# A change to a kernel

A Trainium2 kernel in raw Bass. Each change is traced through the code before it is run; then its result is given, and at the end why.

## The inputs

From the reference program:

~~~python
D_MODEL = 2048
BATCH = 1
SEQ = 256
DEPTH = 2
N_MIXERS = 2
N_ATTN_LAYERS = (DEPTH + 1) // 2
N_CONV_LAYERS = DEPTH // 2
HEAD_DIM = 128
N_HEADS = D_MODEL // HEAD_DIM
N_KV_HEADS = 4
N_REP = N_HEADS // N_KV_HEADS
IDX_HEADS = 16
IDX_DIM = 64
TOPK_MAX = 256
Q_BLOCK = 128
CONV_WIDTH = 3
FFN_HIDDEN = int(math.ceil(8 * D_MODEL / 3 / 256) * 256)
ROPE_THETA = 10000.0
RMS_EPS = 1e-6
Q_COLS = N_HEADS * HEAD_DIM
KV_COLS = N_KV_HEADS * HEAD_DIM
QI_COLS = IDX_HEADS * IDX_DIM
ATTN_IN_COLS = Q_COLS + 2 * KV_COLS + QI_COLS + IDX_DIM + IDX_HEADS
ATTN_SPLITS = (Q_COLS, Q_COLS + KV_COLS, Q_COLS + 2 * KV_COLS,
               Q_COLS + 2 * KV_COLS + QI_COLS, Q_COLS + 2 * KV_COLS + QI_COLS + IDX_DIM)
kernel_name = "hybrid_dsa_shortconv_swiglu"
_drawn_inputs = setup_inputs
def setup_inputs(seed: int = 0) -> dict:
    key = jax.random.key(seed)
    ks = jax.random.split(key, 16)
    f32 = jnp.float32
    def w(k, shape, fan_in):
        return jax.random.normal(k, shape, f32) * (fan_in ** -0.5)
    def gain(k, shape):
        return 1.0 + 0.02 * jax.random.normal(k, shape, f32)
    na, nc = N_ATTN_LAYERS, N_CONV_LAYERS
    return {
        "x": jax.random.normal(ks[0], (BATCH, SEQ, D_MODEL), f32),
        "attn_norm": gain(ks[1], (na, D_MODEL)),
        "attn_w_in": w(ks[2], (na, D_MODEL, ATTN_IN_COLS), D_MODEL),
        "attn_q_norm": gain(ks[3], (na, HEAD_DIM)),
        "attn_k_norm": gain(ks[4], (na, HEAD_DIM)),
        "attn_w_out": w(ks[5], (na, N_HEADS * HEAD_DIM, D_MODEL), N_HEADS * HEAD_DIM),
        "conv_norm": gain(ks[6], (nc, D_MODEL)),
        "conv_w_in": w(ks[7], (nc, D_MODEL, 3 * D_MODEL), D_MODEL),
        "conv_w": w(ks[8], (nc, CONV_WIDTH, D_MODEL), CONV_WIDTH),
        "conv_w_out": w(ks[9], (nc, D_MODEL, D_MODEL), D_MODEL),
        "ffn_norm": gain(ks[10], (DEPTH, D_MODEL)),
        "ffn_w_gate": w(ks[11], (DEPTH, D_MODEL, FFN_HIDDEN), D_MODEL),
        "ffn_w_up": w(ks[12], (DEPTH, D_MODEL, FFN_HIDDEN), D_MODEL),
        "ffn_w_down": w(ks[13], (DEPTH, FFN_HIDDEN, D_MODEL), FFN_HIDDEN),
    }
def setup_inputs(seed=0):
    import zlib
    import numpy as np
    out = dict(_drawn_inputs(seed))
    spreads = {}
    factors = {'attn_q_norm': 8.0, 'attn_k_norm': 8.0, 'conv_norm': 2.828, 'ffn_norm': 3.277}
    for name, (base, spread) in spreads.items():
        noise = np.random.default_rng([zlib.crc32(name.encode()), seed]).standard_normal(out[name].shape)
        drawn = base * np.exp(spread * noise) if base else spread * noise
        out[name] = jnp.asarray(drawn.astype(out[name].dtype))
    for name, factor in factors.items():
        out[name] = (out[name] * factor).astype(out[name].dtype)
    return out
~~~

## The kernel

This version passes the check below. Parts that the changes do not touch are left out, as marked.

~~~python
from contextlib import ExitStack
import numpy as np
import concourse.bass as bass
from concourse import mybir
from concourse.alu_op_type import AluOpType as ALU
ACT = mybir.ActivationFunctionType
F32 = mybir.dt.float32
F32R = mybir.dt.float32r
AX_X = mybir.AxisListType.X
P = 128
TOK = 256
D = 2048
KT = D // P
HEADS, KV, REP, HD = 16, 4, 4, 128
IH, ID = 16, 64
F = 5632
FT = F // P
# ... lines 18 to 36 left out
AO_DONE = tuple(S_AO + AO_SLOTS.index((j, FRONT_SLOTS - 1)) + 1 for j in range(4))
AO_NORM = (14, 18, 24)
S_GU0 = S_AO + 4 * 8
S_DN0 = S_GU0 + (FT // 4) * 16
S_CV = S_DN0 + 4 * 22
S_CO = S_CV + 4 * 24
S_GU1 = S_CO + 4 * 8
S_DN1 = S_GU1 + (FT // 4) * 16
S_END = S_DN1 + 4 * 22
BLOCKS = FT // 4
# ... lines 47 to 50 left out
def trunk(nc, x, x_turned, attn_w_in, attn_w_out, conv_w_in, conv_w_out, w_gate, w_up, w_down,
          gains, head_gains, conv_taps, tables_h, tables_i, ident, bounds, out):
    with ExitStack() as ctx:
        def sb(name, shape, dt=F32, stack=ctx):
            return stack.enter_context(nc.sbuf_tensor(name, shape, dt))
# ... lines 56 to 60 left out
        xs = sb("xs", [P, KT, 2 * TOK], F32R)
# ... lines 62 to 122 left out
        hs = sb("hs", [P, FT, 2 * TOK], F32R, stack=whole)
        whole.close()
        tail_part = ExitStack()
        sb("hs_but_last_blocks", [P, FT - 8, 2 * TOK], F32R, stack=tail_part)
        sx = sb("sx", [P, 4, 4, TOK], F32R, stack=tail_part)
        tail_part.close()
        conv_part = ExitStack()
        sb("conv_outputs", [P, KT, 2 * TOK], F32R, stack=conv_part)
# ... lines 131 to 135 left out
        def by_rows(buf):
            return buf[:, :, :].rearrange("p (a b) t -> p a (b t)", a=2)
        act_rows, gate_rows, b_rows, junk_rows = (by_rows(buf) for buf in (total, gated, b_part, square))
        scaled = total
# ... lines 140 to 146 stand in the diff
        warm_rows = pt[:, 0:P]
        x_cols = res[:, :, :].rearrange("p a (k t) -> p (a k) t", t=TOK)
        x_squares = (square, cross, sums, gated)
        swapped, roped, squared = (by_rows(buf) for buf in (cross, sums, square))
# ... lines 151 to 160 left out
        slot_used = sem("slot_used")
# ... lines 162 to 178 left out
        hidden_step = sem("hidden_step")
        mixed_hidden_hi = sem("mixed_hidden_hi")
        mixed_hidden_ready = sem("mixed_hidden_ready")
# ... lines 182 to 239 left out
        conv_mixed_ready = sem("conv_mixed_ready")
# ... lines 241 to 263 left out
        def merged(*steps):
            out = {}
            for part_steps in steps:
                for at, some in part_steps.items():
                    out[at] = out.get(at, []) + some
            return out
        X_SUM_BANK = 4
        FRONT_BANKS = ((0, 1), (2, 3))
        SCORE_HEADS = tuple(tuple((0, h // 2, h % 2) if i == 0 else
                                  (1 + (4 * (i - 1) + h) // 6, (4 * (i - 1) + h) % 6 // 2, h % 2) for h in range(4))
                            for i in range(4))
        INDEX_HEADS = tuple(tuple(12 + h if i == 0 else 4 * (i - 1) + h for h in range(4)) for i in range(4))
# ... lines 276 to 291 left out
        def at_slot(steps, b, count=FRONT_SLOTS):
            return {j: steps[b, j] for j in range(count) if (b, j) in steps}
        def in_ao(steps):
            return {FRONT_SLOTS * (b - len(FRONT)) + j: some for (b, j), some in steps.items() if b >= len(FRONT)}
        ROW_BANKS = ((2, 3), (0, 1))
        P1, P2, P3, P4, P5, P6, P7, P8 = 0, 2, 4, 3, 1, 6, 7, 5
        MIXED_PAIRS = (2, 3, 5, 6)
# ... lines 299 to 324 stand in the diff
        def ffn_evicts(layer, i):
            return LAYER_EVICTS * layer + EVICTS * i
        def down_evicts(layer, u):
# ... lines 328 to 335 stand in the diff
            def load(n, pos, rows_of, width):
                k = rows_of.shape[0] // P
                if not isinstance(n, int) or n >= DEEP:
# ... lines 339 to 344 left out
            def load_x(k0, k1, arrived):
                sp.dma_start(x_cols[:, k0:k1, :], x_turned[:, k0:k1, :]).then_inc(arrived, 16)
# ... lines 347 to 414 left out
        def _(pe):
            def stream_rows(n, banks, tiles, operand, ready=None, place=0, after=None, first_half=None):
                for s in range(tiles // 2):
# ... lines 418 to 433 left out
                    mm.then_inc(slot_used, 1)
# ... lines 435 to 452 left out
            def turn_res(q, j):
                pe.wait_ge(res_added, 4 * (q - 1) + j + 1)
                if q == 2:
                    pe.wait_ge(evicted, down_evicts(0, j // 2) + EVICT_NO[P7])
# ... lines 457 to 465 left out
            def front_slot(b, s):
# ... lines 467 to 482 left out
                mm.then_inc(slot_used, 1)
# ... lines 484 to 505 left out
            def turn_heads(done):
# ... lines 507 to 510 left out
                mm.then_inc(done, 1)
# ... lines 512 to 537 left out
            def outputs(p):
# ... lines 539 to 543 left out
                later = heads(pt, 1)
# ... lines 545 to 550 left out
            def ao_slot(at):
# ... lines 552 to 569 left out
                mm.then_inc(slot_used, 1)
# ... lines 571 to 574 left out
            for p in range(KV):
                at = Q_BLOCK + 1 + p
                steps = merged(steps, {(at, 2): [lambda p=p: turn_q(p)], (at, 3): [lambda p=p: logits(p)],
# ... lines 578 to 584 left out
            steps = merged(in_ao(steps), {AO_NORM[j] + 2: [lambda j=j: turn_res(1, j)] for j in range(3)})
# ... lines 586 to 597 left out
            def conv_x_mixed(kp, s, form):
                return sx[:, CONV_PLACE[kp], form, 0:P], sx[:, CONV_PLACE[kp], form, P:TOK]
            def x_mixed(kp, s, form):
                return sx[:, FORM_PLACE[kp], form, 0:P], sx[:, FORM_PLACE[kp], form, P:TOK]
            def x_mixed_last(kp, s, form):
# ... lines 603 to 612 stand in the diff
            def plain_slot(n, j, kp, side, pairs, operand, bank_free, p3_done=None):
                ends = kp == pairs - 1
                pe.wait_ge(lo_done, n + j + 1)
                for a, bank in enumerate(((P2, P4), (P3, P8))[side]):
                    if kp == 0:
                        bank_free(bank)
# ... lines 619 to 623 left out
                mm.then_inc(slot_used, 1)
            def mixed_pair(n, kp, mixed_pairs, count, operand, mixed_operand, bank_free):
                s = mixed_pairs.index(kp)
                first, last = s == 0, s == len(mixed_pairs) - 1
                k1, k2 = 2 * kp, 2 * kp + 1
                g, u = 2 * kp % RING, (2 * kp + 1) % RING
                if first:
                    for bank in (P1, P5):
                        bank_free(bank)
                pe.wait_ge(lo_done, n + 2 * kp + 1)
                product(P1, half(operand, k1, 0), *half_slot(g, 0), first, last)
                product(P2, half(operand, k2, 0), *half_slot(g, 1), False, False).then_inc(slot_used, 1)
                pe.wait_ge(lo_done, n + 2 * kp + 2)
                product(P3, mixed_operand(kp, s, 2), *half_slot(u, 1), False, False)
                product(P5, mixed_operand(kp, s, 0), *half_slot(u, 0), first, last).then_inc(slot_used, 1)
                if first:
                    bank_free(P6)
                    bank_free(P7)
                pe.wait_ge(t_ready, 2 * (count + s) + 1)
                product(P6, mixed_operand(kp, s, 1), t_hi[:, 2, :], t_lo[:, 2, :], first, last).then_inc(t_used, 1)
                pe.wait_ge(t_ready, 2 * (count + s) + 2)
                product(P4, half(operand, k2, 1), t_hi[:, 1, :], t_lo[:, 1, :], False, False)
                product(P7, mixed_operand(kp, s, 3), t_hi[:, 0, :], t_lo[:, 0, :], first, last).then_inc(t_used, 1)
            def evicted_of_ffn(layer, i, bank):
                if bank == P1:
                    pe.wait_ge(p1_taken, LAYER_UNITS * layer + i + 1)
                else:
                    pe.wait_ge(evicted, ffn_evicts(layer, i) + EVICT_NO[bank])
            def evicted_of_down(layer, u, bank):
                if bank == P1:
                    pe.wait_ge(p1_taken, LAYER_UNITS * layer + BLOCKS + u + 1)
                elif bank in (P5, P6, P7):
                    pe.wait_ge(evicted, down_evicts(layer, u) + EVICT_NO[bank])
# ... lines 657 to 662 left out
            def ffn(layer, first, q):
# ... lines 664 to 670 left out
                def body(i, first_time):
                    n = first + 16 * i
                    def free_later(bank):
                        evicted_of_ffn(layer, i - 1, bank)
                        if bank in (P6, P7):
                            pe.wait_ge(hidden_ready, BLOCKS * layer + i)
                    bank_free = free_at_first if first_time else free_later
                    for kp in range(KT // 2):
                        if first_time and kp % 2 == 0:
                            pe.wait_ge(xs_ready, 4 * q + kp // 2 + 1)
                        if kp in mixed_of(i):
# ... lines 682 to 684 left out
                            mixed_pair(n, kp, mixed_of(i), LAYER_MIXED * layer + FFN_MIXED * i, xs,
                                       x_mixed_last if last else x_mixed, bank_free)
                        else:
                            plain_slot(n, 2 * kp, kp, 0, KT // 2, xs, bank_free)
                            if kp == 1 and first_time:
                                turn_res(q, 3)
                            elif kp == 1:
                                turn_hidden(BLOCKS * layer + i - 1)
                            plain_slot(n, 2 * kp + 1, kp, 1, KT // 2, xs, bank_free)
                body(0, True)
                with pe.Fori(1, BLOCKS - 1) as i:
                    body(i, False)
                body(BLOCKS - 1, False)
            def down(layer, first):
                blocks = BLOCKS * (layer + 1)
                for u in range(2):
                    n = first + FT * u
                    def bank_free(bank):
                        if u:
                            evicted_of_down(layer, 0, bank)
                        else:
                            evicted_of_ffn(layer, BLOCKS - 1, bank)
                        if bank in (P6, P7):
                            if u == 0:
                                pe.wait_ge(hidden_ready, blocks)
                            elif layer == 0:
                                pe.wait_ge(xs_ready, 10)
# ... lines 712 to 725 stand in the diff
                            turn_res(2, j // 2)
            ffn(0, S_GU0, 1)
            down(0, S_DN0)
# ... lines 729 to 735 left out
            for i in range(CONV_UNITS):
                n = S_CV + 24 * i
                def bank_free(bank):
# ... lines 739 to 748 left out
                for kp in range(KT // 2):
                    if i == 0 and kp % 2 == 0:
                        pe.wait_ge(xs_ready, 4 * 2 + kp // 2 + 1)
                    if kp in CONV_PAIRS[i]:
# ... lines 753 to 759 stand in the diff
                        plain_slot(n, 2 * kp + side, kp, side, KT // 2, xs, bank_free)
                    if kp < 2 and i == 0:
                        turn_res(2, 2 + kp)
# ... lines 763 to 765 left out
                stream_rows(n + KT, (B_BANK, B_BANK + 1), KT, xs, after={2: [lambda: turn_z(i)]})
            def y_wait(k):
                if k in (0, KT - 4):
                    pe.wait_ge(y_ready, 4 if k else 3)
            for j in range(4):
                if j == 0:
                    pe.wait_ge(evicted, conv_evicts(CONV_UNITS - 1) + EVICT_NO[P2])
# ... lines 773 to 776 left out
                stream_rows(S_CO + 8 * j, ROW_BANKS[j % 2], KT, hs, None if j else y_wait,
                            after={2: [lambda: turn_res(3, j - 1)]} if j else {1: [lambda: turn_b(3)]})
            ffn(1, S_GU1, 3)
            down(1, S_DN1)
        @block.scalar
        def _(act):
            def split(first, slots, per_loop=0, i=0, at=0, after_first=None):
                for j in range(at, at + slots):
# ... lines 785 to 789 left out
                    if first + j >= RING:
                        act.wait_ge(slot_used, n - (RING - 1))
# ... lines 792 to 804 left out
            def forms_high(q, j):
                done = 4 * (q // 2) + j
                act.wait_ge(res_turned, 4 * (q - 1) + j + 1)
                act.wait_ge(mixed_step, 4 * (FFN_MIXED * (q // 2) + sum(map(len, MIXED_BY_CHUNK[:j]))))
# ... lines 809 to 813 left out
                act.wait_ge(x_scaled, 4 * done + 4)
                nc.scalar.activation(xs[:, 4 * j:4 * j + 4, 0:TOK], scaled[:, :, :], ACT.Copy).then_inc(x_hi, 1)
            def mixed_x_high(q, kp):
                act.wait_ge(mixed_step, 4 * (FFN_MIXED * (q // 2) + MIXED_PAIRS.index(kp) + 1))
                nc.scalar.activation(sx[:, FORM_PLACE[kp], :, 0:P], mixed, ACT.Copy).then_inc(mixed_hi, 1)
# ... lines 819 to 827 left out
            def front_split(b, j):
# ... lines 829 to 831 left out
                if n >= RING:
                    act.wait_ge(slot_used, n - (RING - 1))
# ... lines 834 to 849 left out
            def evict(b):
                act.wait_ge(slot_used, FRONT_SLOTS * (b + 1))
# ... lines 852 to 874 left out
            def head_squares(b, sums_of, done):
                act.wait_ge(front_taken, 2 * b + 2)
                for a in range(2):
                    for h in range(4):
                        cols = slice(HD * h, HD * (h + 1))
                        nc.scalar.activation(squared[:, a, cols], rows[:, a, cols], ACT.Square,
                                             accum_out=sums_of[:, a, h:h + 1]).then_inc(done, 1)
# ... lines 882 to 947 left out
            def norm_steps(q, j):
                steps = {4: [lambda: res_square(q, j)], 6: [lambda: forms_high(q, j)]}
                forms = [lambda kp=kp: mixed_x_high(q, kp) for kp in MIXED_BY_CHUNK[j]]
                steps = merged(steps, {9 if j == 3 else 7: forms})
                return steps if j < 3 else merged(steps, {9: [lambda: take_root(q)]})
            def two_norm_steps(j):
                return {4: [lambda: res_square(2, j)], 5: [lambda: res_high(2, j, FFN_TURN)],
                        6: [lambda: res_square(2, j + 1)], 7: [lambda: res_high(2, j + 1, FFN_TURN)]}
            def take_p1(unit, n, mixed_pairs, count):
                act.wait_ge(slot_used, n + 2 * mixed_pairs[-1] + 1)
                act.wait_ge(t_ready, 2 * (count + len(mixed_pairs)))
                nc.scalar.activation(gate_rows[:, 0, :], ps[:, P1, :], ACT.Copy).then_inc(p1_taken, 1)
# ... lines 960 to 978 left out
            def unit_slots(first, slots, mixed_pairs, count, steps, per_loop=0, i=0, between=None):
                for j in range(slots):
                    s = mixed_pairs.index(j // 2) if j // 2 in mixed_pairs else None
                    split(first, 1, per_loop, i, j, None if s is None or j % 2 == 0 else count + s + 1)
                    if s is not None and j % 2:
                        if s == 0 and between is not None:
                            between()
                        mixed_high(count + s)
                    for step in steps.get(j, ()):
                        step()
            def ffn(layer, first, q):
                def unit_steps(i):
                    unit = LAYER_UNITS * layer + i
                    count = LAYER_MIXED * layer + FFN_MIXED * i
                    return {0: [lambda: take_p1(unit, first + 16 * i, mixed_of(i), count)], 2: [lambda: silu(layer, i, q)]}
                def unit(i, steps, between=None):
                    unit_slots(first, 16, mixed_of(i), LAYER_MIXED * layer + FFN_MIXED * i, steps, 16, i, between)
                def move_forms():
                    act.wait_ge(hid_turned, BLOCKS * layer + last)
                    nc.scalar.activation(moved_forms[:, :, :], f32(sx[:, FORM_PLACE[MOVED], :, :]),
                                         ACT.Copy).then_inc(forms_moved, 1)
                def later_unit(i):
                    def between():
# ... lines 1002 to 1004 left out
                        hidden_high(BLOCKS * layer + i - 1, i - 1)
                    unit(i, unit_steps(i - 1), between)
                last = BLOCKS - 1
                unit(0, merged(norm_steps(q, 3), {15: [lambda: act.wait_ge(rs_ready, q)]}))
                act.preload_act_table(ACT.Silu)
                with act.Fori(1, last) as i:
# ... lines 1011 to 1032 stand in the diff
                for j in range(4):
                    steps_between(first, slots, norm_steps(q, j - 1) if j else before, at=slots * j)
            def moved(steps, by):
                return {at + by: some for at, some in steps.items()}
# ... lines 1037 to 1041 left out
            def conv_forms_high(s, kp):
                act.wait_ge(slot_used, S_CV)
                act.wait_ge(conv_step, 4 * s + 4)
                nc.scalar.activation(sx[:, CONV_PLACE[kp], :, 0:P], mixed_hidden, ACT.Copy).then_inc(conv_mixed_hi, 1)
            def b_take(i):
                act.wait_ge(slot_used, S_CV + 24 * i + 24)
# ... lines 1048 to 1058 left out
                                     ACT.Copy).then_inc(z_copied, 1)
            def y_high(i):
                act.wait_ge(y_done, i + 1)
                nc.scalar.activation(hs[:, 4 * i:4 * i + 4, 0:TOK], y_full[:, :, :], ACT.Copy).then_inc(y_hi, 1)
# ... lines 1063 to 1069 stand in the diff
                    def take(i=i, n=n):
                        take_p1(BLOCKS + 2 + i, n, CONV_PAIRS[i], conv_mixed(i))
                    unit_slots(n, 24, CONV_PAIRS[i], conv_mixed(i),
                               merged(before, {16: [take], 18: [lambda i=i: c_scale(i)], 23: [lambda i=i: z_copy(i)]}))
                    before = b_steps(i)
                return before
            steps_between(S_AO, len(AO_SLOTS), merged(last_head_steps, *(moved(norm_steps(1, j), AO_NORM[j]) for j in range(3))))
            before = ffn(0, S_GU0, 1)
            before = down(0, S_DN0, before)
            before = conv(before)
            project(S_CO, 3, KT, before)
            before = ffn(1, S_GU1, 3)
            down(1, S_DN1, before)
        @block.vector
        def _(dve):
            tt = nc.vector.tensor_tensor
            def split(first, slots, per_loop=0, i=0, at=0):
                for j in range(at, at + slots):
# ... lines 1088 to 1090 left out
                    tt(w_lo[:, p, :], stage[:, stage_at(first + j), :], f32(w_hi[:, p, :]), ALU.subtract).then_inc(lo_done, 1)
# ... lines 1092 to 1096 left out
            def front_split(b, j):
# ... lines 1098 to 1100 left out
                tt(w_lo[:, p, 0:w], stage[:, stage_at(n), 0:w], f32(w_hi[:, p, 0:w]), ALU.subtract).then_inc(lo_done, 1)
# ... lines 1102 to 1111 left out
            def add_squares(to, of, done, squared_by):
                dve.wait_ge(res_squared, squared_by)
                if done:
                    dve.wait_ge(squares_added, done)
# ... lines 1116 to 1140 left out
            def mix_x(q, kp):
                s, j = MIXED_PAIRS.index(kp), kp // 2
                if j == 3:
                    dve.wait_ge(t_ready, 2 * (LAYER_MIXED * (q // 2) + 2))
# ... lines 1145 to 1152 left out
                tt(mixed[:, 1, :], mixed[:, 0, :], a11, ALU.subtract).then_inc(mixed_step, 1)
                dve.wait_ge(mixed_step, step + 2)
                tt(mixed[:, 2, :], a12, mixed[:, 1, :], ALU.subtract).then_inc(mixed_step, 1)
                tt(mixed[:, 3, :], a21, a11, ALU.subtract).then_inc(mixed_step, 1)
            def mixed_x_low(q, kp):
                s, j = MIXED_PAIRS.index(kp), kp // 2
                dve.wait_ge(mixed_hi, FFN_MIXED * (q // 2) + s + 1)
# ... lines 1160 to 1164 left out
            def res_add(q, j, n_done):
                dve.wait_ge(slot_used, n_done)
# ... lines 1167 to 1186 left out
            def project(first, q, tiles, before):
                slots = tiles // 2
                for j in range(4):
                    steps_between(first, slots, before, at=slots * j)
                    before = norm_steps(q, j, first + slots * (j + 1))
# ... lines 1192 to 1295 left out
            def out_low(p):
                tiles = slice(4 * p, 4 * p + 4)
                for a in range(2):
                    dve.wait_ge(o_hi, 2 * p + a + 1)
                    tt(hs[:, tiles, TOK + a * P:TOK + (a + 1) * P], ps[:, 4 + a, :].rearrange("p (h q) -> p h q", h=4),
                       f32(hs[:, tiles, a * P:(a + 1) * P]), ALU.subtract).then_inc(o_read, 1)
# ... lines 1302 to 1325 left out
            def take_mixed(unit, count, at):
                dve.wait_ge(t_used, 2 * count)
                dve.wait_ge(p1_taken, unit + 1)
                tt(act_rows[:, 0, :], ps[:, P6, :], gate_rows[:, 0, :], ALU.add).then_inc(evicted, 1)
                dve.wait_ge(evicted, at + 1)
                tt(gate_rows[:, 1, :], ps[:, P7, :], act_rows[:, 0, :], ALU.add).then_inc(evicted, 1)
                dve.wait_ge(evicted, at + 2)
                tt(act_rows[:, 1, :], ps[:, P5, :], gate_rows[:, 1, :], ALU.subtract).then_inc(evicted, 1)
                tt(act_rows[:, 0, :], ps[:, P5, :], act_rows[:, 0, :], ALU.subtract).then_inc(evicted, 1)
            def take_gate(at, n):
                dve.wait_ge(slot_used, n + KT - 1)
                dve.wait_ge(evicted, at + 3)
                tt(gate_rows, gate_rows, ps[:, P2:P4 + 1, :], ALU.add).then_inc(evicted, 1)
            def take_up(at, n):
                dve.wait_ge(slot_used, n + KT)
# ... lines 1341 to 1348 left out
            def hidden_low(units, fb):
                dve.wait_ge(hidden_hi, units + 1)
                tiles = bass.ds(4 * fb, 4)
                tt(hs[:, tiles, TOK:], ps[:, FFN_TURN:FFN_TURN + 2, :].rearrange("p b (m t) -> p (b m) t", m=2),
                   f32(hs[:, tiles, 0:TOK]), ALU.subtract).then_inc(hidden_ready, 1)
            def mix_weights(first, i, j, count):
# ... lines 1355 to 1359 left out
                tt(t_raw[:, 2, :], u1, b22, ALU.subtract).then_inc(t_step, 1)
            def mix_left(first, j, count):
                left = stage[:, stage_at(first + j), :].rearrange("p (k n) -> p k n", k=2)
                dve.wait_ge(t_step, 2 * count + 1)
                tt(t_raw[:, 0:2, :], left, bcast(t_raw[:, 2, :], 2), ALU.subtract).then_inc(t_step, 1)
            def mixed_low(count):
                dve.wait_ge(t_high, 2 * count + 1)
                tt(t_lo[:, 2, :], t_raw[:, 2, :], f32(t_hi[:, 2, :]), ALU.subtract).then_inc(t_ready, 1)
                dve.wait_ge(t_high, 2 * count + 2)
                tt(t_lo[:, 0:2, :], t_raw[:, 0:2, :], f32(t_hi[:, 0:2, :]), ALU.subtract).then_inc(t_ready, 1)
            def unit_slots(first, slots, mixed_pairs, count, steps, per_loop=0, i=0, ahead=None, between=None):
                for j in range(slots):
                    s = mixed_pairs.index(j // 2) if j // 2 in mixed_pairs else None
                    if s is not None and j % 2 == 0:
                        if s == 0 and ahead is not None:
                            ahead()
                        mix_weights(first, i, j, count + s)
                    split(first, 1, per_loop, i, j)
                    if s is not None and j % 2 == 0:
                        mix_left(first, j, count + s)
                    if s is not None and j % 2:
                        if s == 0 and between is not None:
                            between()
                        mixed_low(count + s)
                    for step in steps.get(j, ()):
                        step()
            def ffn(layer, first, q, before):
                done = BLOCKS * layer
                def unit_steps(i):
                    n = first + 16 * i
                    unit = LAYER_UNITS * layer + i
                    at = ffn_evicts(layer, i)
                    return {0: [lambda: take_mixed(unit, LAYER_MIXED * layer + FFN_MIXED * i + len(mixed_of(i)), at),
                                lambda: take_gate(at, n)],
                            1: [lambda: take_up(at, n)],
                            3: [lambda: hid(done + i, q, at)]}
                def unit(i, steps, ahead, between=None):
                    unit_slots(first, 16, mixed_of(i), LAYER_MIXED * layer + FFN_MIXED * i, steps, 16, i, ahead, between)
                def later_unit(i):
                    unit(i, unit_steps(i - 1), lambda: dve.wait_ge(hid_made, 2 * (done + i)),
                         lambda: hidden_low(done + i - 1, i - 1))
                last = BLOCKS - 1
                unit(0, before, lambda: dve.wait_ge(res_squared, 4 + 8 * q))
                with dve.Fori(1, last) as i:
# ... lines 1404 to 1412 stand in the diff
                tt(whole_hidden, f32(hs[:, k1:k1 + 2, 0:TOK]), f32(hs[:, k1:k1 + 2, TOK:]), ALU.add).then_inc(whole_made, 1)
                dve.wait_ge(whole_made, done + 1)
                a11, a21 = (whole_hidden[:, 0, a * P:(a + 1) * P] for a in range(2))
                a12, a22 = (whole_hidden[:, 1, a * P:(a + 1) * P] for a in range(2))
                tt(mixed_hidden[:, 0, :], a21, a22, ALU.add).then_inc(hidden_step, 1)
                dve.wait_ge(hidden_step, 4 * done + 1)
                tt(mixed_hidden[:, 1, :], mixed_hidden[:, 0, :], a11, ALU.subtract).then_inc(hidden_step, 1)
# ... lines 1420 to 1440 stand in the diff
                        tt(columns(u, side), columns(u, side), rows, ALU.add).then_inc(rows_in, 1)
                def add_bank(u, side):
                    dve.wait_ge(rows_in, 4 * layer + 2 * u + side + 1)
                    dve.wait_ge(slot_used, first + FT * (u + 1) - (0 if side else TAIL_PAIRS))
                    b = (P2, P3)[side]
                    tt(columns(u, side), columns(u, side), ps[:, b:b + 2, :], ALU.add).then_inc(part_done, 1)
                def takes(u):
                    return {TAKE_SLOT: [lambda: take(u)], TAKE_SLOT + 1: [lambda: add_rows(u)]}
                def adds(u):
# ... lines 1450 to 1460 stand in the diff
                for a, b in enumerate((P3, P8)):
                    dve.wait_ge(rows_in, 8)
                    if a:
                        dve.wait_ge(slot_used, S_END)
# ... lines 1465 to 1473 left out
            def mix_conv(s, kp):
                k1 = 2 * kp
                dve.wait_ge(res_squared, 4 + 8 + 8)
# ... lines 1477 to 1483 stand in the diff
                a11, a21 = (whole_hidden[:, 0, a * P:(a + 1) * P] for a in range(2))
                a12, a22 = (whole_hidden[:, 1, a * P:(a + 1) * P] for a in range(2))
                tt(mixed_hidden[:, 0, :], a21, a22, ALU.add).then_inc(conv_step, 1)
                dve.wait_ge(conv_step, 4 * s + 1)
                tt(mixed_hidden[:, 1, :], mixed_hidden[:, 0, :], a11, ALU.subtract).then_inc(conv_step, 1)
                dve.wait_ge(conv_step, 4 * s + 2)
                tt(mixed_hidden[:, 2, :], a12, mixed_hidden[:, 1, :], ALU.subtract).then_inc(conv_step, 1)
                tt(mixed_hidden[:, 3, :], a21, a11, ALU.subtract).then_inc(conv_step, 1)
            def conv_forms_low(s, kp):
                dve.wait_ge(conv_mixed_hi, s + 1)
                at = CONV_PLACE[kp]
                tt(sx[:, at, :, P:TOK], mixed_hidden, f32(sx[:, at, :, 0:P]), ALU.subtract).then_inc(conv_mixed_ready, 1)
# ... lines 1496 to 1517 left out
            def conv_low(i):
                dve.wait_ge(y_hi, i + 1)
                tt(hs[:, 4 * i:4 * i + 4, TOK:], y_full[:, :, :], f32(hs[:, 4 * i:4 * i + 4, 0:TOK]),
                   ALU.subtract).then_inc(y_ready, 1)
            def b_steps(i):
                return {0: [lambda: conv_taps(i, 1)], 1: [lambda: conv_taps(i, 2)], 5: [lambda: conv_gate(i)],
                        7: [lambda: conv_low(i)]}
# ... lines 1525 to 1532 stand in the diff
                    at = conv_evicts(i)
                    def take(i=i, n=n, at=at):
                        if i:
                            dve.wait_ge(z_turned, i)
                        take_mixed(BLOCKS + 2 + i, conv_mixed(i + 1), at)
                        take_gate(at, n)
                    unit_slots(n, 24, CONV_PAIRS[i], conv_mixed(i),
                               merged(before, {16: [take], 17: [lambda n=n, at=at: take_up(at, n)],
                                               19: [lambda i=i: z_mult(i)], 23: [lambda i=i: conv_taps(i, 0)]}),
                               ahead=(lambda i=i: dve.wait_ge(z_made, 2 * i)) if i else None)
                    before = b_steps(i)
                return before
            def moved(steps, by):
                return {at + by: some for at, some in steps.items()}
            steps_between(S_AO, len(AO_SLOTS), merged(last_head_steps, *(
                moved(norm_steps(1, j, AO_DONE[j]), AO_NORM[j]) for j in range(3))))
            before = norm_steps(1, 3, AO_DONE[3])
            before = ffn(0, S_GU0, 1, before)
            before = down(0, S_DN0, before)
            before = conv(before)
            before = project(S_CO, 3, KT, before)
            before = ffn(1, S_GU1, 3, before)
            down(1, S_DN1, before)
        @block.gpsimd
        def _(pool):
# ... lines 1558 to 1568 left out
            def ffn(layer, first):
                def unit(i):
                    for s, kp in enumerate(mixed_of(i)):
                        k1 = slice(2 * kp * P, (2 * kp + 1) * P)
                        add_b11(first, 2 * kp + 1, 16, i, w_gate[layer][k1, :][:, bass.ds(WIDE * i, WIDE)],
                                LAYER_MIXED * layer + FFN_MIXED * i + s)
                unit(0)
                with pool.Fori(1, BLOCKS - 1) as i:
                    unit(i)
# ... lines 1578 to 1587 stand in the diff
                for s, kp in enumerate(CONV_PAIRS[i]):
                    k1 = slice(2 * kp * P, (2 * kp + 1) * P)
                    add_b11(S_CV + 24 * i, 2 * kp + 1, 0, 0, conv_w_in[k1, D + WIDE * i:D + WIDE * (i + 1)],
                            conv_mixed(i) + s)
            ffn(1, S_GU1)
            down(1, S_DN1)
def shape_constants():
# ... lines 1595 to 1602 left out
    for a, (c0, c1) in enumerate(COLS):
# ... lines 1604 to 1607 left out
    return table(HD), table(ID), np.eye(P, dtype=np.float32).reshape(P, 1, P), bounds
def kernel(x, attn_norm, attn_w_in, attn_q_norm, attn_k_norm, attn_w_out, conv_norm, conv_w_in, conv_w,
# ... lines 1610 to 1612 left out
    def by_partition(a):
        a = np.asarray(a).reshape(-1, KT, P)
# ... lines 1615 to 1635 left out
~~~

## The check

Each version is built for the chip and then run in the instruction-level simulator with its race detector on. The run must end, and the outputs must be finite and agree with the reference within bounds. A version can fail by a data race, a semaphore race, a deadlock, NaN or inf, wrong values, a read of memory that it has not written, or a refusal by the build. The simulator fills memory that was never written with NaN and refuses most reads of bytes that still belong to an earlier tile.

## Change 1, to the kernel above

~~~diff
--- before.py
+++ after.py
@@ -140,7 +140,7 @@
         mixed = gated[:, 0:2, :].rearrange("p a (b t) -> p (a b) t", b=2)
         whole_hidden = total[:, 0:2, :]
         mixed_hidden = total[:, 2:4, :].rearrange("p a (b t) -> p (a b) t", b=2)
-        sh = xs[:, KT // 2:, :].rearrange("p k (b t) -> p (k b) t", b=2)
+        sh = xs[:, :, :].rearrange("p k (b t) -> p (k b) t", b=2)
         def f32(ap):
             return ap.bitcast(F32)
         ps = ctx.enter_context(nc.psum_tensor("ps", [P, 8, 512], F32))
@@ -299,26 +299,29 @@
         LAST_MIXED = (2, 5, 6)
         MOVED = 6
         FORM_PLACE = {3: 0, 6: 1, 2: 2, 5: 3}
-        CONV_PLACE = {4: 0, 2: 1, 6: 2}
+        CONV_PLACE = {6: 0, 2: 1, 5: 2, 3: 3}
         MIXED_BY_CHUNK = tuple(tuple(kp for kp in MIXED_PAIRS if kp // 2 == j) for j in range(4))
         EVICTS = 6
         EVICT_NO = {P6: 1, P7: 2, P5: 4, P2: 5, P4: 5, P3: 6, P8: 6}
-        DN_PAIRS = (6, 9, 12, 15, 18)
+        DN_PAIRS = (((6, 8, 11, 13, 16, 18), (5, 6, 8, 9, 11, 13, 14, 16, 18)),
+                    ((6, 8, 11, 13, 16, 18), (3, 5, 6, 8, 9, 11, 13, 14, 16, 18)))
+        DN_FORMS = ({6: 7, 8: 9, 11: 14, 13: 18, 16: 20, 18: 28, 5: FT + 2, 9: FT + 14, 14: FT + 20},
+                    {6: 7, 8: 9, 11: 14, 13: 18, 16: 20, 18: 28, 3: FT + 1, 5: FT + 4, 9: FT + 14, 14: FT + 20})
         TAIL_PAIRS = 3
         DOWN_SLOTS = (*((j // 2, j % 2) for j in range(FT - 2 * TAIL_PAIRS)),
                       *((kp, side) for side in range(2) for kp in range(FT // 2 - TAIL_PAIRS, FT // 2)))
         DOWN_EVICTS = 4
-        CONV_FORMS = (4, 6, 2)
-        FORM_SLOTS = (7, 13, 19, 25, 31)
+        CONV_FORMS = (5, 6, 2, 3)
         TAKE_SLOT = 41
         CONV_UNITS = 4
         LAYER_EVICTS = EVICTS * (BLOCKS + CONV_UNITS) + 2 * DOWN_EVICTS
         LAYER_UNITS = BLOCKS + 2 + CONV_UNITS
-        CONV_PAIRS = ((4, 6), *((2, 4, 6),) * (CONV_UNITS - 1))
+        CONV_PAIRS = ((5, 6), *((2, 3, 5, 6),) * (CONV_UNITS - 1))
         CONV_MIXED = sum(map(len, CONV_PAIRS))
-        FFN_MIXED, DN_MIXED = len(MIXED_PAIRS), len(DN_PAIRS)
+        FFN_MIXED = len(MIXED_PAIRS)
+        DN_MIXED = tuple(sum(map(len, pairs)) for pairs in DN_PAIRS)
         ALL_FFN_MIXED = (BLOCKS - 1) * FFN_MIXED + len(LAST_MIXED)
-        LAYER_MIXED = ALL_FFN_MIXED + 2 * DN_MIXED + CONV_MIXED
+        LAYER_MIXED = ALL_FFN_MIXED + DN_MIXED[0] + CONV_MIXED
         def mixed_of(i):
             return LAST_MIXED if isinstance(i, int) and i == BLOCKS - 1 else MIXED_PAIRS
         TURN_BANK, B_BANK, FFN_TURN = 0, 6, 6
@@ -328,8 +331,20 @@
             return LAYER_EVICTS * layer + EVICTS * BLOCKS + DOWN_EVICTS * u
         def conv_evicts(i):
             return EVICTS * (BLOCKS + i) + 2 * DOWN_EVICTS
+        def down_mixed(layer, u):
+            return LAYER_MIXED * layer + ALL_FFN_MIXED + sum(map(len, DN_PAIRS[layer][:u]))
+        def forms_made(layer, s):
+            return len(DN_FORMS[0]) * layer + s
+        def form_of(layer, kp):
+            return list(DN_FORMS[layer]).index(kp)
+        def form_store(layer, s):
+            if layer:
+                return sh[:, 3 * s:3 * s + 3, :]
+            if s < KT // 3:
+                return sh[:, KT + 3 * s:KT + 3 * s + 3, :]
+            return sx[:, s - KT // 3, 0:3, :]
         def conv_mixed(i):
-            return ALL_FFN_MIXED + 2 * DN_MIXED + sum(map(len, CONV_PAIRS[:i]))
+            return ALL_FFN_MIXED + DN_MIXED[0] + sum(map(len, CONV_PAIRS[:i]))
         block = ctx.enter_context(nc.Block())
         @block.sync
         def _(sp):
@@ -603,10 +618,11 @@
                 if kp != MOVED:
                     return x_mixed(kp, s, form)
                 return moved_forms[:, form, 0:P], moved_forms[:, form, P:TOK]
-            def hidden_mixed(kp, s, form):
+            def hidden_mixed(layer, kp, form):
                 if form == 3:
                     return half(hs, 2 * kp, 1)
-                return sh[:, 3 * s + form, 0:P], sh[:, 3 * s + form, P:TOK]
+                place = form_store(layer, form_of(layer, kp))
+                return place[:, form, 0:P], place[:, form, P:TOK]
             def half_slot(slot, kk):
                 cols = slice(kk * WIDE, (kk + 1) * WIDE)
                 return w_hi[:, slot, cols], w_lo[:, slot, cols]
@@ -712,14 +728,14 @@
                     if u == 0:
                         pe.wait_ge(hidden_ready, blocks - 1)
                     for j, (kp, side) in enumerate(DOWN_SLOTS):
-                        if kp not in DN_PAIRS:
+                        if kp not in DN_PAIRS[layer][u]:
                             plain_slot(n, j, kp, side, FT // 2, hs, bank_free,
                                        half_made if u and layer and j == FT - 1 else None)
                         elif side == 0:
-                            if u == 0:
-                                pe.wait_ge(mixed_hidden_ready, DN_MIXED * layer + DN_PAIRS.index(kp) + 1)
-                            mixed_pair(n, kp, DN_PAIRS, LAYER_MIXED * layer + ALL_FFN_MIXED + DN_MIXED * u, hs,
-                                       hidden_mixed, bank_free)
+                            if kp not in DN_PAIRS[layer][0] or u == 0:
+                                pe.wait_ge(mixed_hidden_ready, forms_made(layer, form_of(layer, kp) + 1))
+                            mixed_pair(n, kp, DN_PAIRS[layer][u], down_mixed(layer, u), hs,
+                                       lambda kp, s, form: hidden_mixed(layer, kp, form), bank_free)
                         if u == 0 and j == 2:
                             turn_hidden(blocks - 1)
                         if layer == 0 and u and j in (1, 3):
@@ -753,7 +769,7 @@
                         if i == 0:
                             pe.wait_ge(conv_mixed_ready, CONV_PAIRS[0].index(kp) + 1)
                         elif i == 1:
-                            pe.wait_ge(conv_mixed_ready, 3)
+                            pe.wait_ge(conv_mixed_ready, len(CONV_FORMS))
                         mixed_pair(n, kp, CONV_PAIRS[i], conv_mixed(i), xs, conv_x_mixed, bank_free)
                         continue
                     for side in range(2):
@@ -1011,22 +1027,25 @@
                     later_unit(i)
                 later_unit(last)
                 return merged(unit_steps(last), {6: [lambda: hidden_high(BLOCKS * layer + last, last)]})
-            def hidden_forms_high(layer, s):
-                act.wait_ge(slot_used, S_DN1 if layer else S_DN0)
-                act.wait_ge(hidden_step, 4 * (DN_MIXED * layer + s) + 4)
-                nc.scalar.activation(sh[:, 3 * s:3 * s + 3, 0:P], mixed_hidden[:, 0:3, :],
+            def hidden_forms_high(layer, kp):
+                s = form_of(layer, kp)
+                place = form_store(layer, s)
+                first = S_DN1 if layer else S_DN0
+                act.wait_ge(slot_used, first if kp in DN_PAIRS[layer][0] else first + 2 * kp + 2)
+                act.wait_ge(hidden_step, 4 * forms_made(layer, s) + 4)
+                nc.scalar.activation(place[:, :, 0:P], mixed_hidden[:, 0:3, :],
                                      ACT.Copy).then_inc(mixed_hidden_hi, 1)
-                nc.scalar.activation(hs[:, 2 * DN_PAIRS[s], P:TOK], mixed_hidden[:, 3, :],
+                nc.scalar.activation(hs[:, 2 * kp, P:TOK], mixed_hidden[:, 3, :],
                                      ACT.Copy).then_inc(mixed_hidden_hi, 1)
             def down(layer, first, before):
-                def count(u):
-                    return LAYER_MIXED * layer + ALL_FFN_MIXED + DN_MIXED * u
+                pairs = DN_PAIRS[layer]
                 def take(u):
-                    return lambda: take_p1(LAYER_UNITS * layer + BLOCKS + u, first + FT * u, DN_PAIRS, count(u))
-                forms = {at: [lambda s=s: hidden_forms_high(layer, s)] for s, at in enumerate(FORM_SLOTS)}
-                unit_slots(first, FT, DN_PAIRS, count(0), merged(before, forms, {TAKE_SLOT: [take(0)]}))
-                unit_slots(first + FT, FT, DN_PAIRS, count(1),
-                           merged({TAKE_SLOT: [take(1)]}, {} if layer else two_norm_steps(0)))
+                    return lambda: take_p1(LAYER_UNITS * layer + BLOCKS + u, first + FT * u, pairs[u], down_mixed(layer, u))
+                forms = {at + 1: [lambda kp=kp: hidden_forms_high(layer, kp)] for kp, at in DN_FORMS[layer].items()}
+                later = {at - FT: some for at, some in forms.items() if at >= FT}
+                unit_slots(first, FT, pairs[0], down_mixed(layer, 0), merged(before, forms, {TAKE_SLOT: [take(0)]}))
+                unit_slots(first + FT, FT, pairs[1], down_mixed(layer, 1),
+                           merged(later, {TAKE_SLOT: [take(1)]}, {} if layer else two_norm_steps(0)))
                 return merged(two_norm_steps(2), {9: [lambda: take_root(2)]})
             def project(first, q, tiles, before):
                 slots = tiles // 2
@@ -1063,7 +1082,7 @@
             def b_steps(i):
                 return {3: [lambda: b_take(i)], 6: [lambda: y_high(i)]}
             def conv(before):
-                forms = {at: [lambda s=s: conv_forms_high(s, CONV_FORMS[s])] for s, at in enumerate((8, 10, 22))}
+                forms = {at: [lambda s=s: conv_forms_high(s, CONV_FORMS[s])] for s, at in enumerate((8, 10, 21, 22))}
                 before = merged(before, {10: [lambda: act.wait_ge(rs_ready, 2)]}, forms)
                 for i in range(CONV_UNITS):
                     n = S_CV + 24 * i
@@ -1404,9 +1423,9 @@
                     later_unit(i)
                 later_unit(last)
                 return merged(unit_steps(last), {6: [lambda: hidden_low(done + last, last)]})
-            def mix_hidden(layer, s):
-                done = DN_MIXED * layer + s
-                k1 = 2 * DN_PAIRS[s]
+            def mix_hidden(layer, kp):
+                done = forms_made(layer, form_of(layer, kp))
+                k1 = 2 * kp
                 dve.wait_ge(hid_turned, BLOCKS * (layer + 1))
                 if done:
                     dve.wait_ge(mixed_hidden_ready, done)
@@ -1420,21 +1439,25 @@
                 dve.wait_ge(hidden_step, 4 * done + 2)
                 tt(mixed_hidden[:, 2, :], a12, mixed_hidden[:, 1, :], ALU.subtract).then_inc(hidden_step, 1)
                 tt(mixed_hidden[:, 3, :], a21, a11, ALU.subtract).then_inc(hidden_step, 1)
-            def mixed_hidden_low(layer, s):
-                k1 = 2 * DN_PAIRS[s]
-                dve.wait_ge(mixed_hidden_hi, 2 * (DN_MIXED * layer + s) + 2)
-                tt(sh[:, 3 * s:3 * s + 3, P:TOK], mixed_hidden[:, 0:3, :], f32(sh[:, 3 * s:3 * s + 3, 0:P]), ALU.subtract)
+            def mixed_hidden_low(layer, kp):
+                s = form_of(layer, kp)
+                k1 = 2 * kp
+                place = form_store(layer, s)
+                if kp not in DN_PAIRS[layer][0]:
+                    dve.wait_ge(slot_used, (S_DN1 if layer else S_DN0) + 2 * kp + 2)
+                dve.wait_ge(mixed_hidden_hi, 2 * forms_made(layer, s) + 2)
+                tt(place[:, :, P:TOK], mixed_hidden[:, 0:3, :], f32(place[:, :, 0:P]), ALU.subtract)
                 tt(hs[:, k1, TOK + P:], mixed_hidden[:, 3, :], f32(hs[:, k1, P:TOK]),
                    ALU.subtract).then_inc(mixed_hidden_ready, 1)
             def down(layer, first, before):
-                done = LAYER_MIXED * layer + ALL_FFN_MIXED
+                pairs = DN_PAIRS[layer]
                 part_done = out_ready if layer else res_added
                 def columns(u, side):
                     return res[:, :, WIDE * (2 * u + side):WIDE * (2 * u + side + 1)]
                 def take(u):
                     if u and layer == 0:
                         dve.wait_ge(res_squared, 4 + 8 + 4)
-                    take_mixed(LAYER_UNITS * layer + BLOCKS + u, done + DN_MIXED * (u + 1), down_evicts(layer, u))
+                    take_mixed(LAYER_UNITS * layer + BLOCKS + u, down_mixed(layer, u + 1), down_evicts(layer, u))
                 def add_rows(u):
                     dve.wait_ge(evicted, down_evicts(layer, u) + DOWN_EVICTS)
                     for side, rows in enumerate((gate_rows, act_rows)):
@@ -1450,11 +1473,12 @@
                     return {0: [lambda: add_bank(u, 0)], 1: [lambda: add_bank(u, 1)]}
                 def norm(j):
                     return {5: [lambda: res_low(2, j, FFN_TURN)], 7: [lambda: res_low(2, j + 1, FFN_TURN)]}
-                forms = merged({at: [lambda s=s: mix_hidden(layer, s)] for s, at in enumerate(FORM_SLOTS)},
-                               {at + 1: [lambda s=s: mixed_hidden_low(layer, s)] for s, at in enumerate(FORM_SLOTS)})
-                unit_slots(first, FT, DN_PAIRS, done, merged(before, forms, takes(0)))
-                unit_slots(first + FT, FT, DN_PAIRS, done + DN_MIXED,
-                           merged(adds(0), {} if layer else norm(0), takes(1)))
+                forms = merged({at: [lambda kp=kp: mix_hidden(layer, kp)] for kp, at in DN_FORMS[layer].items()},
+                               {at + 1: [lambda kp=kp: mixed_hidden_low(layer, kp)] for kp, at in DN_FORMS[layer].items()})
+                later = {at - FT: some for at, some in forms.items() if at >= FT}
+                unit_slots(first, FT, pairs[0], down_mixed(layer, 0), merged(before, forms, takes(0)))
+                unit_slots(first + FT, FT, pairs[1], down_mixed(layer, 1),
+                           merged(adds(0), later, {} if layer else norm(0), takes(1)))
                 if layer == 0:
                     return merged(adds(1), norm(2), {8: [lambda: ss_sum(2)], 10: [lambda: rs_step(2)]})
                 add_bank(1, 0)
@@ -1477,7 +1501,7 @@
                 dve.wait_ge(xs_ready, 4 * 2 + kp // 2 + 1)
                 if s:
                     dve.wait_ge(conv_mixed_ready, s)
-                if s == 2:
+                if s >= 2:
                     dve.wait_ge(z_turned, 1)
                 tt(whole_hidden, f32(xs[:, k1:k1 + 2, 0:TOK]), f32(xs[:, k1:k1 + 2, TOK:]), ALU.add).then_inc(conv_whole, 1)
                 dve.wait_ge(conv_whole, s + 1)
@@ -1525,8 +1549,9 @@
             def set_zeros():
                 nc.vector.memset(z[:, :, 0:2], 0.0).then_inc(zeros_set, 1)
             def conv(before):
-                forms = merged({at: [lambda s=s: mix_conv(s, CONV_FORMS[s])] for s, at in enumerate((7, 9, 21))},
-                               {at: [lambda s=s: conv_forms_low(s, CONV_FORMS[s])] for s, at in enumerate((8, 10, 22))})
+                forms = merged({at: [lambda s=s: mix_conv(s, CONV_FORMS[s])] for s, at in enumerate((7, 9, 20))},
+                               {at: [lambda s=s: conv_forms_low(s, CONV_FORMS[s])] for s, at in enumerate((8, 10, 21))},
+                               {21: [lambda: mix_conv(3, CONV_FORMS[3])], 22: [lambda: conv_forms_low(3, CONV_FORMS[3])]})
                 before = merged(before, {3: [set_zeros]}, forms)
                 for i in range(CONV_UNITS):
                     n = S_CV + 24 * i
@@ -1578,10 +1603,10 @@
                 unit(BLOCKS - 1)
             def down(layer, first):
                 for u in range(2):
-                    for s, kp in enumerate(DN_PAIRS):
+                    for s, kp in enumerate(DN_PAIRS[layer][u]):
                         k1 = slice(2 * kp * P, (2 * kp + 1) * P)
                         add_b11(first + FT * u, 2 * kp + 1, 0, 0, w_down[layer][k1, 2 * WIDE * u:2 * WIDE * u + WIDE],
-                                LAYER_MIXED * layer + ALL_FFN_MIXED + DN_MIXED * u + s)
+                                down_mixed(layer, u) + s)
             ffn(0, S_GU0)
             down(0, S_DN0)
             for i in range(CONV_UNITS):
~~~

### Trace

1. The hunks, in order.
 - `sh` now views all of `xs`: 16 x 512 columns become 32 x 256.
 - `CONV_PLACE`, `CONV_FORMS` and `CONV_PAIRS` grow to four forms. `DN_PAIRS` becomes per layer and per u, and `DN_FORMS` gives kp to slot. The mixed counts follow.
 - New helpers `down_mixed`, `forms_made`, `form_of` and `form_store` choose a store in `sh` or `sx`.
 - PE: `hidden_mixed`, the `mixed_hidden_ready` waits in down, and the conv wait with `len(CONV_FORMS)`.
 - ACT: `hidden_forms_high`, `down`, conv slots (8, 10, 21, 22).
 - DVE: `mix_hidden`, `mixed_hidden_low`, `down`, `mix_conv` (`s >= 2`), conv slots.
 - Pool: `add_b11` indices per u.

2. Counts. Layer 0 has u=0 with 6 pairs and u=1 with 9, so `DN_MIXED[0]` = 15. `ALL_FFN_MIXED` = 10*4+3 = 43. `down_mixed(0,0)` = 43, `down_mixed(0,1)` = 49, and `down_mixed(0,2)` = 58. `conv_mixed(0)` = 43+15 = 58. Conv adds 2+12 = 14, so `LAYER_MIXED` = 72. Layer 1 starts at 72, its down at 115 and 121, ending at 131. PE, ACT, DVE and Pool all use the same helper, so the `t_ready` and `t_used` numbering agrees.

3. Form counts. `DN_FORMS[0]` has 9 keys and `DN_FORMS[1]` has 10. `forms_made(1, s)` = 9+s. Each form adds 4 to `hidden_step`, 2 to `mixed_hidden_hi` and 1 to `mixed_hidden_ready`. Form s=6 of layer 0 waits for 24+4 = 28, 14 and 6 respectively. These are consistent.

4. Can a u=1 form miss its reader or stall? Layer 0 kp 5 is mixed at DVE slot FT+2 and finished at FT+3, and PE reads it at u=1 slot 10. kp 9 is made at FT+14 and read at slot 18; kp 14 is made at FT+20 and read at 28. In layer 1, kp 3 is made at FT+1 and read at 6. The wait `first + 2 * kp + 2` is 12, 20 and 30 slots into u=0, already behind. The order DVE mix, ACT high, DVE low has no cycle in the printed lines. It also keeps ACT from overwriting `hs[:, 2 * kp, P:TOK]` before the plain u=0 slots have read it.

5. Scratch in `total`. `act_rows` views the whole of `total`, and `add_rows(0)` reads it at slot 42. The next writer is `mix_hidden` at u=1 slot 1 or 2. `merged(adds(0), later, ...)` runs `add_bank(0, 1)` first at slot 1, and it waits for `rows_in` of side 1. The read is complete before `whole_hidden` is written, so this pair is ordered.

6. Store bounds. Layer 1: s=9 uses `sh[:, 27:30]`, below 32. Layer 0: `KT // 3` = 5, so s=0..4 use `sh[:, 16:31]`, the upper half of `xs`, which the early chunks of the next norm leave alone. s=5..8 use `sx[:, 0..3, 0:3, :]`. All are inside their tensors.

7. Which bytes is `sx`? `hs` is [P, 44, 512] and is taken on `whole`, which is then closed. `tail_part` takes `sb("hs_but_last_blocks", [P, FT - 8, 2 * TOK])`, then `sx` of 4*4*256 = 4096 columns, exactly 8 tiles of 512. The filler puts `sx` on tiles 36..43 of `hs`: place 0 on tiles 36 and 37, place 1 on 38 and 39, place 2 on 40 and 41, place 3 on 42 and 43. The allocations between 62 and 122 are left out, so the common base rests on the filler's name and on a second witness. That witness is the last FFN block: `LAST_MIXED` drops kp 3 (place 0), and `move_forms` copies `MOVED` = 6 (place 1) away; block 9 is written to tiles 36..39 in that same unit. The layout agrees.

8. Is `sx` free during down of layer 0? Down reads all 44 tiles in both u. `DOWN_SLOTS` takes pair 18 (tiles 36, 37) at slots 36 and 37 and pairs 19..21 at slots 38..43. The wait `slot_used` at `S_DN0` only retires the FFN's reads of `sx`. `conv_forms_high` waits for `S_CV`, after down's last hs read; `hidden_forms_high` has no such wait for `sx`.

9. Form s=5, kp=18, slots 28 and 29 of u=0. ACT writes `place[:, :, 0:P]`: tile 36 columns 0:128, tile 36 columns 256:384, tile 37 columns 0:128. It then writes form 3 to `hs[:, 36, P:TOK]`, tile 36 columns 128:256. The hidden values of tile 36 and part of tile 37 are lost, although PE at slot 36 still asks for `half(operand, k1, 0)` and both halves of k2.

10. DVE follows with `mixed_hidden_low(0, 18)`. The first `tt` writes `place[:, :, P:TOK]`; its form 0 part is tile 36 columns 128:256. This instruction has no increment. The next `tt` reads `f32(hs[:, k1, P:TOK])`, the same tile 36 columns 128:256, with no wait between. The Trainium skill's Vector engine page says the pipeline drain does not make a same-engine read after write safe. Both also write tile 36 columns 384:512: form 1's low part, and `hs[:, k1, TOK + P:]`. Before the change these two went to `xs` and `hs`, disjoint buffers. Here the overlap is met on every schedule.

11. Later forms: s=6, 7 and 8 in u=1 overwrite tiles 38..43 before slots 38..43 of u=1 read them. Were nothing flagged, layer 0's down product would be finite but wrong.

12. Conv. Form s=2 is mixed at 20 and lowered at 21; form 3 is mixed at 21 and lowered at 22. In the merge for slot 21, `conv_forms_low` of s=2 comes before `mix_conv(3)`, so the `conv_mixed_ready` wait of 3 is fed. ACT does highs at 21 and 22. Pairs 5 and 6 need counts 1 and 2 in unit 0; unit 1 needs 4. The four conv places are distinct and wait for `S_CV`. This closes.

13. Weighing. Counts, bounds and conv hold. The `sx` store of layer 0 lies over live hidden tiles. Its first consequence is the unordered pair of DVE accesses in `mixed_hidden_low(0, 18)`, reached before PE turns the damage into wrong sums. The forecast is a data race, with wrong values next.

Verdict before the run: it fails with a data race (chance of passing: 8 in 100).

### Result

The version failed with a data race.

~~~text
RaceCondition: Single-core race (core 0)
READ(hs) without proper synchronization with prior op WRITE(sx) which is DVE instruction #876, but this READ is only synchronized with DVE instructions through #874.
Prior Instruction I-12583 : DVE TensorTensor wait:S[mixed_hidden_hi]>=12 out=[dt.float32r@sx_set+128:[[4096, 128], [256, 3], [1, 128]]] in=[dt.float32@total_set+512:[[1024, 128], [1, 384]], dt.float32@sx_set:[[4096, 128], [256, 3], [1, 128]]] op=AluOpType.subtract 
Current Instruction I-12584 : DVE TensorTensor out=[dt.float32r@hs_set+18816:[[22528, 128], [1, 128]]] in=[dt.float32@total_set+896:[[1024, 128], [1, 128]], dt.float32@hs_set+18560:[[22528, 128], [1, 128]]] op=AluOpType.subtract  update:S[mixed_hidden_ready]++1
~~~

## Why change 1 failed

Another version passed the same check. Against the failing version:

~~~diff
--- before.py
+++ after.py
@@ -141,6 +141,7 @@
         whole_hidden = total[:, 0:2, :]
         mixed_hidden = total[:, 2:4, :].rearrange("p a (b t) -> p (a b) t", b=2)
         sh = xs[:, :, :].rearrange("p k (b t) -> p (k b) t", b=2)
+        hv = hs[:, :, :].rearrange("p k (b t) -> p (k b) t", b=2)
         def f32(ap):
             return ap.bitcast(F32)
         ps = ctx.enter_context(nc.psum_tensor("ps", [P, 8, 512], F32))
@@ -303,9 +304,9 @@
         MIXED_BY_CHUNK = tuple(tuple(kp for kp in MIXED_PAIRS if kp // 2 == j) for j in range(4))
         EVICTS = 6
         EVICT_NO = {P6: 1, P7: 2, P5: 4, P2: 5, P4: 5, P3: 6, P8: 6}
-        DN_PAIRS = (((6, 8, 11, 13, 16, 18), (5, 6, 8, 9, 11, 13, 14, 16, 18)),
+        DN_PAIRS = (((6, 8, 11, 13, 16), (6, 8, 9, 11, 13, 14, 16, 18)),
                     ((6, 8, 11, 13, 16, 18), (3, 5, 6, 8, 9, 11, 13, 14, 16, 18)))
-        DN_FORMS = ({6: 7, 8: 9, 11: 14, 13: 18, 16: 20, 18: 28, 5: FT + 2, 9: FT + 14, 14: FT + 20},
+        DN_FORMS = ({6: 7, 8: 9, 11: 14, 13: 18, 16: 24, 9: FT + 10, 14: FT + 14, 18: FT + 20},
                     {6: 7, 8: 9, 11: 14, 13: 18, 16: 20, 18: 28, 3: FT + 1, 5: FT + 4, 9: FT + 14, 14: FT + 20})
         TAIL_PAIRS = 3
         DOWN_SLOTS = (*((j // 2, j % 2) for j in range(FT - 2 * TAIL_PAIRS)),
@@ -342,7 +343,13 @@
                 return sh[:, 3 * s:3 * s + 3, :]
             if s < KT // 3:
                 return sh[:, KT + 3 * s:KT + 3 * s + 3, :]
-            return sx[:, s - KT // 3, 0:3, :]
+            return hv[:, 3 * s - KT + 1:3 * s - KT + 4, :]
+        def form_free(layer, kp):
+            first = S_DN1 if layer else S_DN0
+            s = form_of(layer, kp)
+            if layer == 0 and s >= KT // 3:
+                return first + FT + (3 * s - KT + 3) // 2 + 1
+            return first if kp in DN_PAIRS[layer][0] else first + 2 * kp + 2
         def conv_mixed(i):
             return ALL_FFN_MIXED + DN_MIXED[0] + sum(map(len, CONV_PAIRS[:i]))
         block = ctx.enter_context(nc.Block())
@@ -1030,8 +1037,7 @@
             def hidden_forms_high(layer, kp):
                 s = form_of(layer, kp)
                 place = form_store(layer, s)
-                first = S_DN1 if layer else S_DN0
-                act.wait_ge(slot_used, first if kp in DN_PAIRS[layer][0] else first + 2 * kp + 2)
+                act.wait_ge(slot_used, form_free(layer, kp))
                 act.wait_ge(hidden_step, 4 * forms_made(layer, s) + 4)
                 nc.scalar.activation(place[:, :, 0:P], mixed_hidden[:, 0:3, :],
                                      ACT.Copy).then_inc(mixed_hidden_hi, 1)
@@ -1444,7 +1450,7 @@
                 k1 = 2 * kp
                 place = form_store(layer, s)
                 if kp not in DN_PAIRS[layer][0]:
-                    dve.wait_ge(slot_used, (S_DN1 if layer else S_DN0) + 2 * kp + 2)
+                    dve.wait_ge(slot_used, form_free(layer, kp))
                 dve.wait_ge(mixed_hidden_hi, 2 * forms_made(layer, s) + 2)
                 tt(place[:, :, P:TOK], mixed_hidden[:, 0:3, :], f32(place[:, :, 0:P]), ALU.subtract)
                 tt(hs[:, k1, TOK + P:], mixed_hidden[:, 3, :], f32(hs[:, k1, P:TOK]),
~~~

In layer 0, `form_store` returns `sx[:, s - KT // 3, 0:3, :]` from s = 5 on. `sx` is allocated behind the filler of `FT - 8` tiles, so place 0 covers tiles 36 and 37 of `hs`. Form s = 5 is kp 18, whose fourth form goes to `hs[:, 36, P:TOK]`.

In `mixed_hidden_low(0, 18)`, I-12583 waits for `mixed_hidden_hi` >= 12 (2*5 + 2) and writes from sx+128 in steps of 256, without an increment. Its form 0 part is tile 36, columns 128:256. I-12584 reads hs+18560 = 36*512 + 128, the same bytes, with no wait between. The rule, from the message and the skill's Vector engine page, is that a same-engine read after write on DVE needs synchronization, such as a semaphore.

The repair stores the extra layer 0 forms in `hv`, at tiles 0 to 4, behind `form_free`. It also takes kp 18 out of the u = 0 pairs and drops kp 5. The fourth forms go to tiles 18, 28 and 36, so the two unordered instructions no longer share bytes. That removes the cause instead of adding a wait.

A chip would be harmed too: the form overwrites live hidden values, and PE waits for that very form before it reads pair 18's second tile.

The trace in hindsight. The forecast was right. Steps 7 to 10 decided it: the `sx` layout over tiles 36 to 43, kp 18 as form s = 5, and two DVE instructions meeting on tile 36, columns 128:256. The message's offsets +128 and +18560 match them. Step 7 inferred the common base from the filler's name and the last FFN block, since the allocations are left out; the result settles that `sx` and `hs` share these bytes. The wrong sums foreseen in steps 9 and 11 were not run, since the checker stopped first. The passing version has neither overlap, because no down form goes to `sx` there. The conv part of step 12 stands unchanged in the passing version.

To carry over. When a change moves a store into a buffer allocated over another one, work out which tiles it aliases, then check them against tiles still to be read and against the same helper's other writes, since of two DVE instructions without a wait or an explicit drain between them, the second may not touch bytes that the first writes.
